# A change to a kernel

A Trainium2 kernel in Tile for eight cores. Each change is traced through the code before it is run; then its result is given, and at the end why.

## The inputs

From the reference program:

~~~python
D_MODEL = 1024
BATCH = 1
SEQ = 2048
DEPTH = 1
CHUNK = 64
Q_BLOCK = 128
EPS = 1e-6
D_MIX = D_MODEL
M_HEADS = 4
M_WIDTH = D_MIX // 2
M_HEAD_DIM = M_WIDTH // M_HEADS
CONV_WIDTH = 4
A_HEADS = 4
A_WIDTH = D_MIX - M_WIDTH
A_HEAD_DIM = A_WIDTH // A_HEADS
A_QK_DIM = A_HEAD_DIM // 2
IN_SIZES = (2 * M_WIDTH, M_WIDTH, M_WIDTH, M_HEADS, M_HEADS, A_WIDTH, A_WIDTH, A_WIDTH)
IN_COLS = sum(IN_SIZES)
IN_SPLITS = tuple(int(s) for s in np.cumsum(IN_SIZES)[:-1])
N_GROUPS = 4
EXPERTS_PER_GROUP = 8
N_EXPERTS = N_GROUPS * EXPERTS_PER_GROUP
TOP_K = 2
D_EXPERT = D_MODEL // 2
MOE_BLOCK = 256
kernel_name = 'hymba_mlstm_diffattn_hmoe_block'
_drawn_inputs = setup_float32
def setup_float32(seed: int = 0) -> dict:
    key = jax.random.key(0)
    ks = jax.random.split(key, 24)
    nrm = jax.random.normal
    f32 = jnp.float32
    L = DEPTH
    gain = lambda k, n: 1.0 + 0.01 * nrm(k, (L, n), f32)
    return {
        'x': nrm(ks[0], (BATCH, SEQ, D_MODEL), f32),
        'norm1_w': gain(ks[1], D_MODEL),
        'w_in': nrm(ks[2], (L, D_MODEL, IN_COLS), f32) * D_MODEL ** -0.5,
        'b_igate': 0.1 * nrm(ks[3], (L, M_HEADS), f32),
        'b_fgate': jnp.linspace(3.0, 6.0, M_HEADS, dtype=f32)[None, :] + 0.1 * nrm(ks[4], (L, M_HEADS), f32),
        'conv_w': nrm(ks[5], (L, CONV_WIDTH, 2 * M_WIDTH), f32) * CONV_WIDTH ** -0.5,
        'conv_b': 0.01 * nrm(ks[6], (L, 2 * M_WIDTH), f32),
        'm_norm_w': gain(ks[7], M_HEAD_DIM),
        'q_norm_w': gain(ks[8], A_QK_DIM),
        'k_norm_w': gain(ks[9], A_QK_DIM),
        'lambda_q1': 0.1 * nrm(ks[10], (L, A_QK_DIM), f32),
        'lambda_k1': 0.1 * nrm(ks[11], (L, A_QK_DIM), f32),
        'lambda_q2': 0.1 * nrm(ks[12], (L, A_QK_DIM), f32),
        'lambda_k2': 0.1 * nrm(ks[13], (L, A_QK_DIM), f32),
        'a_norm_w': gain(ks[14], A_HEAD_DIM),
        'w_out': nrm(ks[15], (L, D_MIX, D_MODEL), f32) * D_MIX ** -0.5,
        'norm2_w': gain(ks[16], D_MODEL),
        'w_group': nrm(ks[17], (L, D_MODEL, N_GROUPS), f32) * D_MODEL ** -0.5,
        'b_group': 0.01 * nrm(ks[18], (L, N_GROUPS), f32),
        'w_expert': nrm(ks[19], (L, D_MODEL, N_EXPERTS), f32) * D_MODEL ** -0.5,
        'b_expert': 0.01 * nrm(ks[20], (L, N_EXPERTS), f32),
        'w_gate': nrm(ks[21], (L, N_EXPERTS, D_MODEL, D_EXPERT), f32) * D_MODEL ** -0.5,
        'w_up': nrm(ks[22], (L, N_EXPERTS, D_MODEL, D_EXPERT), f32) * D_MODEL ** -0.5,
        'w_down': nrm(ks[23], (L, N_EXPERTS, D_EXPERT, D_MODEL), f32) * D_EXPERT ** -0.5,
    }
def setup_float32(seed=0):
    import zlib
    import numpy as np
    out = dict(_drawn_inputs(seed))
    spreads = {}
    factors = {'b_igate': 64.0,
     'conv_b': 4.506,
     'm_norm_w': 3.869,
     'q_norm_w': 5.106,
     'k_norm_w': 4.231,
     'lambda_q1': 5.857,
     'a_norm_w': 4.498,
     'norm2_w': 3.208,
     'b_group': 5.835,
     'b_expert': 4.807}
    for name, (base, spread) in spreads.items():
        noise = np.random.default_rng([zlib.crc32(name.encode()), seed]).standard_normal(out[name].shape)
        drawn = base * np.exp(spread * noise) if base else spread * noise
        out[name] = __import__('jax').numpy.asarray(drawn.astype(out[name].dtype))
    for name, factor in factors.items():
        out[name] = (out[name] * factor).astype(out[name].dtype)
    return out
def setup_inputs():
    return {k: jnp.asarray(v).astype(jnp.bfloat16) for k, v in setup_float32(0).items()}
~~~

## The kernel

This version passes the check below. Parts that the changes do not touch are left out, as marked.

~~~python
import math
from contextlib import ExitStack
import concourse.bass as bass
from concourse import mybir
A = mybir.AluOpType
AF = mybir.ActivationFunctionType
AX = mybir.AxisListType
F32 = mybir.dt.float32
BF = mybir.dt.bfloat16
F16 = mybir.dt.float16
I32 = mybir.dt.int32
U32 = mybir.dt.uint32
GROUPS = [list(range(8))]
# ... lines 14 to 19 left out
def kernel(tc, ins, outs):
    nc = tc.nc
    V, S, G, T = nc.vector, nc.scalar, nc.gpsimd, nc.tensor
# ... lines 23 to 30 left out
    xall = [nc.dram_tensor(f"xall{a}", [1024, 1024], BF, kind="Internal") for a in range(2)]
    pc = [nc.dram_tensor(f"pc{a}", [1024, 1024], BF, kind="Internal") for a in range(2)]
    es = ExitStack()
    with es:
        per = es.enter_context(tc.sbuf_pool(name="per", bufs=1))
        ps = es.enter_context(tc.psum_pool(name="ps", bufs=2))
        sm = es.enter_context(tc.sbuf_pool(name="sm", bufs=2))
        def pst(tag, shape, dt=F32):
            return ps.tile(shape, dt, name="ps_" + tag, tag=tag)
# ... lines 40 to 44 left out
        identh = per.tile([128, 128], F16, name="identh")
# ... lines 46 to 57 left out
        mrow = per.tile([1, 2, 128], F16, name="mrow")
# ... lines 59 to 74 left out
        pB = esB.enter_context(tc.sbuf_pool(name="pB", bufs=1, side="right"))
        esP = ExitStack()
        pP = esP.enter_context(tc.sbuf_pool(name="pP", bufs=1))
        pb2 = esP.enter_context(tc.sbuf_pool(name="pb2", bufs=2))
# ... lines 79 to 87 left out
        vr = per.tile([28, 128], BF, name="vr")
        dma(out=vr[0:8, :], in_=ins["norm1_w"][0].rearrange("(k p) -> k p", p=128))
        wv = ins["w_in"][0].rearrange("(k p) n -> p k n", p=128)
        wA = pP.tile([128, 8, 386], BF, name="wA")
        wG = pP.tile([128, 8, 8], BF, name="wG")
        wB = pP.tile([128, 8, 256], BF, name="wB")
        dma(out=wA[:, :, 0:64], in_=wv[:, :, bass.ds(pid * 64 + 2056, 64)])
        dma(out=wA[:, :, 64:128], in_=wv[:, :, bass.ds(pid * 64 + 2568, 64)])
        dma(out=wG[:], in_=wv[:, :, 2048:2056])
        dma(out=wA[:, :, 130:258], in_=wv[:, :, bass.ds(head * 128 + 3080, 128)])
        dma(out=wA[:, :, 258:322], in_=wv[:, :, bass.ds(pid * 64 + 1024, 64)])
        dma(out=wA[:, :, 322:386], in_=wv[:, :, bass.ds(pid * 64 + 1536, 64)])
# ... lines 100 to 103 left out
        bqk = pP.tile([128, 2, 64], BF, name="bqk")
# ... lines 105 to 115 left out
        bgt = per.tile([128, 2, 4], BF, name="bgt")
        dma(out=bgt[:, 0, :], in_=ins["b_igate"][0].partition_broadcast(128))
        dma(out=bgt[:, 1, :], in_=ins["b_fgate"][0].partition_broadcast(128))
        lamv = pP.tile([128, 4, 64], BF, name="lamv")
        for k, nme in enumerate(["lambda_q1", "lambda_k1", "lambda_q2", "lambda_k2"]):
            dma(out=lamv[:, k, :], in_=ins[nme][0].partition_broadcast(128))
        brb = per.tile([128, 36], BF, name="brb")
        dma(out=brb[:, 0:4], in_=ins["b_group"][0].partition_broadcast(128))
        dma(out=brb[:, 4:36], in_=ins["b_expert"][0].partition_broadcast(128))
        w2b = per.tile([128, 1024], BF, name="w2b")
        dma(out=w2b[:], in_=ins["norm2_w"][0].partition_broadcast(128))
        wrb = per.tile([128, 8, 36], BF, name="wrb")
        dma(out=wrb[:, :, 0:4], in_=ins["w_group"][0].rearrange("(k p) n -> p k n", p=128))
        dma(out=wrb[:, :, 4:36], in_=ins["w_expert"][0].rearrange("(k p) n -> p k n", p=128))
        xo = per.tile([128, 2, 1024], BF, name="xo")
# ... lines 131 to 133 left out
        def load_expert(pool, g, which="gu"):
            for nme, key, dct in (("g", "w_gate", eg), ("u", "w_up", eu)):
                if nme in which:
                    t = pool.tile([128, 8, 512], BF, name=f"e{nme}{g}")
                    dma(out=t[:], in_=ins[key][0][bass.ds(pid + 8 * g, 1)].rearrange("e (k p) f -> p (e k) f", p=128))
                    dct[g] = t
        def load_down(pool, g):
            td = pool.tile([128, 4, 1024], BF, name=f"ed{g}")
            dma(out=td[:], in_=ins["w_down"][0][bass.ds(pid + 8 * g, 1)].rearrange("e (k p) f -> p (e k) f", p=128))
            ed[g] = td
        x1 = [per.tile([128, 1024], F32, name=f"x1{a}") for a in range(2)]
        zt = x1[0][:, 0:512].bitcast(BF)
        V.memset(x1[0][:, 0:512], 0.0)
        vc = per.tile([128, 28], F32, name="vc")
        pv = pst("tp", [128, 28], BF)
        T.transpose(pv[:, 0:8], vr[0:8, :], identb[0:8, 0:8])
        V.tensor_copy(vc[:, 0:8], pv[:, 0:8])
        w1s = per.tile([128, 8], F32, name="w1s")
        V.tensor_scalar(out=w1s[:], in0=vc[:, 0:8], scalar1=32.0, scalar2=None, op0=A.mult)
        cw = per.tile([128, 10], F32, name="cw")
        wan = per.tile([128, 1], F32, name="wan")
        wqk = pP.tile([128, 64], F32, name="wqk")
        lp = pP.tile([128, 2, 64], F32, name="lp")
        lsum = per.tile([128, 2], F32, name="lsum")
        lexp = per.tile([128, 2], F32, name="lexp")
        neglam = per.tile([128, 1], F32, name="neglam")
        gb = per.tile([128, 2], F32, name="gb")
        brt = per.tile([128, 36], F32, name="brt")
        wr = per.tile([128, 8, 36], F32, name="wr")
        def small_vectors():
            pv = pst("tp", [128, 28], BF)
# ... lines 165 to 171 left out
            V.tensor_reduce(out=lsum[:], in_=lp[:], axis=AX.X, op=A.add)
            S.activation(out=lexp[:], in_=lsum[:], func=AF.Exp)
            V.scalar_tensor_tensor(out=neglam[:], in0=lexp[:, 1:2], scalar=-(0.8 - 0.6), in1=lexp[:, 0:1], op0=A.add, op1=A.subtract)
            V.tensor_copy(gb[:].unsqueeze(2), bgt[:, :, bass.ds(head, 1)])
            V.tensor_copy(brt[:], brb[:])
            for kt in range(8):
                G.tensor_scalar(out=wr[:, kt, :], in0=wrb[:, kt, :], scalar1=vc[:, 8 + kt:9 + kt], scalar2=None, op0=A.mult)
        oh8 = pP.tile([8, 4, 128], F16, name="oh8")
        oh8s = pP.tile([8, 4], F32, name="oh8s")
        V.tensor_reduce(out=oh8s[:], in_=identf[0:8, 0:8].rearrange("p (j h) -> p j h", h=2), axis=AX.X, op=A.add)
        V.tensor_copy(oh8[:], oh8s[:].unsqueeze(2).to_broadcast([8, 4, 128]))
        ss = pB.tile([128, 16], F32, name="ss")
        rs = pB.tile([128, 16], F32, name="rs")
        vx = pB.tile([128, 16, 129], F16, name="vx")
        mm = pB.tile([128, 16, 2, 65], F16, name="mm")
        gt = pB.tile([128, 16, 2], F32, name="gt")
        pre = [pP.tile([128, 3 + 2048], F16, name=f"pre{s}") for s in range(2)]
        qkT = [pB.tile([128, 2048], F16, name=f"qkT{s}") for s in range(2)]
        xT, QK, KB, QB, SD, rbs, qks, t4s = [], [], [], [], [], {}, {}, {}
        whi = pP.tile([128, 8, 386], F16, name="whi")
        wlo = pP.tile([128, 8, 130], F16, name="wlo")
        wB16 = pP.tile([128, 8, 256], F16, name="wB16")
        def stage_x(g):
            xTg = pb2.tile([128, 8, 512], BF, name="xT", tag="xT")
            xT.append(xTg)
            for j in range(4):
                i = 4 * g + j
                pt = pst("tp", [128, 8, 128], BF)
                for kt in range(8):
                    T.transpose(pt[:, kt, :], xts[i][:, kt * 128:(kt + 1) * 128], identb[:])
                (V.tensor_copy if j % 2 == 0 else S.copy)(xTg[:, :, j * 128:(j + 1) * 128], pt[:])
                junk = pb2.tile([128, 1024], BF, name="junk", tag="junk")
                S.activation(out=junk[:], in_=xts[i][:], func=AF.Square, accum_out=ss[:, i:i + 1])
            t4 = pb2.tile([128, 4], F32, name="t4", tag="t4", bufs=3)
# ... lines 206 to 208 left out
            rhl = pb2.tile([128, 4, 2], F16, name="rhl", tag="rhl")
# ... lines 210 to 212 left out
        def stage_proj(g):
            xTg = xT[g]
            qk = pb2.tile([128, 4, 130], F32, name="qk", tag="qk")
            qks[g] = qk
            for j in range(4):
                i = 4 * g + j
                pa = pst("mm", [128, 386])
                for kt in range(8):
                    lx = xTg[:, kt, j * 128:(j + 1) * 128]
                    if kt > 0:
                        T.matmul(pa[:, 0:130], lhsT=lx, rhs=wlo[:, kt, :], start=False, stop=False, skip_group_check=True)
                    T.matmul(pa[:], lhsT=lx, rhs=whi[:, kt, :], start=(kt == 0), stop=(kt == 7), skip_group_check=True)
                    if kt == 0:
                        T.matmul(pa[:, 0:130], lhsT=lx, rhs=wlo[:, kt, :], start=False, stop=False, skip_group_check=True)
                S.copy(qk[:, j, :], pa[:, 0:130])
                V.tensor_scalar(out=vx[:, i, 0:128], in0=pa[:, 130:258], scalar1=rs[:, i:i + 1], scalar2=None, op0=A.mult)
                V.tensor_scalar(out=mm[:, i, :, 0:64], in0=pa[:, 258:386].rearrange("p (a f) -> p a f", a=2), scalar1=rs[:, i:i + 1], scalar2=None, op0=A.mult)
            V.tensor_tensor(out=gt[:, 4 * g:4 * g + 4, :], in0=qk[:, :, 128:130], in1=rs[:, 4 * g:4 * g + 4].unsqueeze(2).to_broadcast([128, 4, 2]), op=A.mult)
        def stage_qk(g):
            qk = qks[g]
            qv = qk[:, :, 0:128].rearrange("p j (c f) -> p j c f", c=2)
            sq = pb2.tile([128, 4, 2, 64], F32, name="sq", tag="sq", bufs=1)
            S.activation(out=sq[:], in_=qv, func=AF.Square)
            s8 = pb2.tile([128, 8], F32, name="s8", tag="s8")
            V.tensor_reduce(out=s8[:], in_=sq[:].rearrange("p j c f -> p (j c) f"), axis=AX.X, op=A.add)
            e4 = pb2.tile([128, 4], F32, name="e4", tag="e4")
            V.tensor_scalar(out=e4[:], in0=t4s[g][:], scalar1=64 * EPS, scalar2=None, op0=A.mult)
            V.tensor_tensor(out=s8[:].rearrange("p (j c) -> p j c", c=2), in0=s8[:].rearrange("p (j c) -> p j c", c=2), in1=e4[:].unsqueeze(2).to_broadcast([128, 4, 2]), op=A.add)
            rn = pb2.tile([128, 8], F32, name="rn", tag="rn")
            G.tensor_tensor(out=rn[:], in0=s8[:], in1=mhalf[:, 0:8], op=A.pow)
            rnv = rn[:].rearrange("p (j c) -> p j c", c=2)
            qn = pb2.tile([128, 4, 2, 64], F32, name="qn", tag="qn")
            V.tensor_tensor(out=qn[:], in0=qv, in1=rnv.unsqueeze(3).to_broadcast([128, 4, 2, 64]), op=A.mult)
            qw = pb2.tile([128, 4, 64], F32, name="qw", tag="qw")
            G.tensor_tensor(out=qw[:], in0=qn[:, :, 0, :], in1=wqk[:].unsqueeze(1).to_broadcast([128, 4, 64]), op=A.mult)
            SA = pb2.tile([128, 4, 2, 64], F16, name="SA", tag="SA")
            SB = pb2.tile([128, 4, 2, 64], F16, name="SB", tag="SB")
            SC = pb2.tile([128, 4, 65], F16, name="SC", tag="SC")
            SDg = pB.tile([128, 4, 65], F16, name=f"SD{g}")
            SD.append(SDg)
            S.activation(out=SB[:], in_=qn[:, :, 1, :].unsqueeze(2).to_broadcast([128, 4, 2, 64]), func=AF.Copy, scale=8.0)
            S.activation(out=SA[:, :, 0, :], in_=qw[:], func=AF.Copy, scale=8.0)
# ... lines 255 to 258 left out
            QKg = pB.tile([128, 2, 512], F16, name=f"QK{g}")
            KBg = pB.tile([65, 512], F16, name=f"KB{g}")
            QK.append(QKg); KB.append(KBg)
            pt = pst("tp", [128, 2, 512], F16)
            for j in range(4):
                T.transpose(pt[:, 1, j * 128:(j + 1) * 128], SB[:, j].rearrange("p c f -> p (c f)"), identh[:])
            for j in range(4):
                T.transpose(pt[:, 0, j * 128:(j + 1) * 128], SA[:, j].rearrange("p c f -> p (c f)"), identh[:])
            V.tensor_copy(QKg[:], pt[:])
            pt = pst("tp", [128, 512], F16)
            for j in range(4):
                T.transpose(pt[0:65, j * 128:(j + 1) * 128], SC[:, j, :], identh[:])
            V.tensor_copy(KBg[:], pt[0:65, :])
        def stage_mqk(g):
            rhl = rbs[g]
            prT = pst("tp", [8, 128], F16)
            T.transpose(prT[:], rhl[:].rearrange("p j h -> p (j h)"), identh[:])
            rrow = pb2.tile([8, 128], F16, name="rrow", tag="rrow")
            V.tensor_copy(rrow[:], prT[:])
            prb = pst("mm", [128, 4, 128])
            for j in range(4):
                T.matmul(prb[:, j, :], lhsT=oh8[:, j, :], rhs=rrow[:], start=True, stop=True)
            rb = pb2.tile([128, 512], F32, name="rb", tag="rb")
            S.copy(rb[:], prb[:].rearrange("p a b -> p (a b)"))
            for s in range(2):
                pb = pst("s", [128, 512])
                for kt in range(8):
                    T.matmul(pb[:], lhsT=wB16[:, kt, s * 128:(s + 1) * 128], rhs=xT[g][:, kt, :], start=(kt == 0), stop=(kt == 7))
                pr = pre[s]
                o = 512 * g
                V.tensor_tensor(out=pr[:, 3 + o:3 + o + 512], in0=pb[:], in1=rb[:], op=A.mult)
                y = pb2.tile([128, 512], F32, name="y", tag="y")
                S.activation(out=y[:], in_=pr[:, o:o + 512], func=AF.Identity, scale=cw[:, 4 * s:4 * s + 1], bias=cw[:, 8 + s:9 + s])
                for tp in range(1, 4):
                    V.scalar_tensor_tensor(out=y[:], in0=pr[:, o + tp:o + tp + 512], scalar=cw[:, 4 * s + tp:4 * s + tp + 1], in1=y[:], op0=A.mult, op1=A.add)
# ... lines 294 to 304 stand in the diff
        G.memset(vx[:, :, 128:129], 1.0)
        G.memset(mm[:, :, 0, 64:65], 1.0)
        for s_ in range(2):
            G.memset(pre[s_][:, 0:3], 0.0)
        stage_x(1)
        stage_proj(0)
        small_vectors()
        stage_mqk(0)
        stage_qk(0)
        stage_x(2)
        stage_proj(1)
        stage_mqk(1)
# ... lines 317 to 325 stand in the diff
        pW = es.enter_context(tc.sbuf_pool(name="pW", bufs=1, reuse_waits="tile"))
        pb2 = esB.enter_context(tc.sbuf_pool(name="pa2", bufs=2, side="right", reuse_waits="tile"))
        load_expert(pW, 0)
        load_down(pW, 0)
# ... lines 330 to 334 left out
                dma(out=pc[a][k * 128:(k + 1) * 128, :], in_=zt)
        pM = es.enter_context(tc.sbuf_pool(name="pM", bufs=1))
        pd2 = es.enter_context(tc.sbuf_pool(name="pd2", bufs=2))
        esC = ExitStack()
# ... lines 339 to 344 stand in the diff
        fab = pB.tile([128, 16], F32, name="fab")
        V.scalar_tensor_tensor(out=fab[:], in0=gif[:, 1, :], scalar=-1.0, in1=gif[:, 1, :], op0=A.mult, op1=A.min)
        fe = pB.tile([128, 16], F32, name="fe")
        S.activation(out=fe[:], in_=fab[:], func=AF.Exp)
        fl = pB.tile([128, 16], F32, name="fl")
        S.activation(out=fl[:], in_=fe[:], func=AF.Ln, bias=1.0)
        V.scalar_tensor_tensor(out=gif[:, 1, :], in0=gif[:, 1, :], scalar=0.0, in1=fl[:], op0=A.min, op1=A.subtract)
        pg = pst("tp", [16, 2, 128])
        for k in range(2):
            T.transpose(pg[:, k, :], gif[:, k, :], identf[:])
        gr = pB.tile([16, 2, 128], F32, name="gr")
        V.tensor_copy(gr[:], pg[:])
        R3 = pB.tile([16, 3, 128], F32, name="R3")
        bi = pB.tile([16, 128], F32, name="bi")
        V.tensor_tensor_scan(out=bi[:], data0=gr[:, 1, :], data1=zer16[0:16, :], initial=0.0, op0=A.add, op1=A.add)
        po1 = pst("tp", [16, 1])
        T.matmul(po1[:], lhsT=us[0:16, 0:16], rhs=bi[:, 127:128], start=True, stop=True)
        off = pB.tile([16, 1], F32, name="off")
        V.tensor_copy(off[:], po1[:])
        V.tensor_scalar(out=R3[:, 2, :], in0=bi[:], scalar1=off[:], scalar2=None, op0=A.add)
        V.tensor_tensor(out=R3[:, 0, :], in0=gr[:, 0, :], in1=R3[:, 2, :], op=A.subtract)
        cm = pB.tile([16, 128], F32, name="cm")
        V.tensor_tensor_scan(out=cm[:], data0=R3[:, 0, :], data1=R3[:, 0, :], initial=0.0, op0=A.max, op1=A.max)
        po2 = pst("tp", [1, 16])
        T.matmul(po2[:], lhsT=cm[:, 127:128], rhs=identf[0:16, 0:16], start=True, stop=True)
        mrw = pB.tile([1, 17], F32, name="mrw")
        V.memset(mrw[:, 0:1], 0.0)
        trow = pB.tile([1, 16], F32, name="trow")
        V.tensor_copy(trow[:], po2[:])
        V.tensor_tensor_scan(out=mrw[:, 1:17], data0=trow[:], data1=trow[:], initial=0.0, op0=A.max, op1=A.max)
        po3 = pst("tp", [16, 1])
        T.matmul(po3[:], lhsT=mrw[:, 0:16], rhs=onesf[0:1, 0:1], start=True, stop=True)
        mpc = pB.tile([16, 1], F32, name="mpc")
        V.tensor_copy(mpc[:], po3[:])
        V.tensor_scalar(out=R3[:, 1, :], in0=cm[:], scalar1=mpc[:], scalar2=None, op0=A.max)
        nml = pB.tile([16, 2, 128], F16, name="nml")
        V.tensor_scalar(out=nml[:, 0, :], in0=R3[:, 1, :], scalar1=-1.0, scalar2=None, op0=A.mult)
        V.scalar_tensor_tensor(out=nml[:, 1, :], in0=R3[:, 1, :], scalar=-1.0, in1=nml[:, 0, :], op0=A.mult, op1=A.subtract)
        pbc = pst("tp", [128, 17])
        T.matmul(pbc[:], lhsT=onesf[0:1, :], rhs=mrw[:], start=True, stop=True)
        mbc = pB.tile([128, 17], F32, name="mbc")
        V.tensor_copy(mbc[:], pbc[:])
        pt3 = pst("tp", [128, 3, 16])
        for k in range(3):
            T.transpose(pt3[:, k, :], R3[:, k, :], identf[0:16, 0:16])
        tok = pB.tile([128, 3, 16], F32, name="tok")
        V.tensor_copy(tok[:], pt3[:])
        LSC = -0.5 * math.log(128.0)
        ab = pB.tile([128, 16], F32, name="ab")
        V.tensor_scalar(out=ab[:], in0=tok[:, 0, :], scalar1=LSC, scalar2=None, op0=A.add)
        ge = pB.tile([128, 4, 16], F32, name="ge")
        V.tensor_tensor(out=ge[:, 0, :], in0=tok[:, 0, :], in1=mbc[:, 1:17], op=A.subtract)
        V.scalar_tensor_tensor(out=ge[:, 1, :], in0=mbc[:, 0:16], scalar=LSC, in1=tok[:, 1, :], op0=A.add, op1=A.subtract)
        V.tensor_tensor(out=ge[:, 2, :], in0=mbc[:, 0:16], in1=mbc[:, 1:17], op=A.subtract)
        V.scalar_tensor_tensor(out=ge[:, 3, :], in0=tok[:, 2, :], scalar=-1.0, in1=tok[:, 1, :], op0=A.mult, op1=A.subtract)
        V.tensor_scalar(out=ge[:, 3, :], in0=ge[:, 3, :], scalar1=85.0, scalar2=None, op0=A.min)
# ... lines 401 to 408 stand in the diff
            for j in range(4):
                i = 4 * g + j
                T.transpose(pk[:, j, :], qkT[1][:, i * 128:(i + 1) * 128], identh[:])
            ktok = pb2.tile([128, 4, 128], F16, name="ktok", tag="ktok")
            S.copy(ktok[:], pk[:])
            wvt = pb2.tile([128, 4, 65], F16, name="wvt", tag="wvt")
            V.tensor_tensor(out=wvt[:], in0=mm[:, 4 * g:4 * g + 4, 0, :], in1=gx[:, 0, 4 * g:4 * g + 4].unsqueeze(2).to_broadcast([128, 4, 65]), op=A.mult)
            pu = pst("mm", [128, 4, 65])
            for j in range(4):
                T.matmul(pu[:, j, :], lhsT=ktok[:, j, :], rhs=wvt[:, j, :], start=True, stop=True)
            for j in range(4):
                i = 4 * g + j
                C = pb2.tile([128, 65], F32, name="C", tag="C")
# ... lines 422 to 425 left out
                Ch = pb2.tile([128, 65], F16, name="Ch", tag="Ch", bufs=6)
                S.copy(Ch[:], C[:])
                Chs.append((Ch, C))
            pd = pst("s", [128, 4, 128])
            T.matmul(pd[:].rearrange("p a b -> p (a b)"), lhsT=identb[:], rhs=cmask[:].rearrange("p a b -> p (a b)"), start=True, stop=False, skip_group_check=True)
            for j in range(4):
                for k in range(2):
                    T.matmul(pd[:, j, :], lhsT=oh16[:, 4 * g + j, :], rhs=nml[:, k, :], start=False, stop=(k == 1), skip_group_check=True)
            D = pb2.tile([128, 4, 128], F32, name="D", tag="D", bufs=1)
            for j in range(4):
                S.activation(out=D[:, j, :], in_=pd[:, j, :], func=AF.Exp, bias=ab[:, 4 * g + j:4 * g + j + 1])
            pS = pst("s", [128, 4, 128])
            for j in range(4):
                i = 4 * g + j
                T.matmul(pS[:, j, :], lhsT=qkT[1][:, i * 128:(i + 1) * 128], rhs=qkT[0][:, i * 128:(i + 1) * 128], start=True, stop=True)
            Pm = pb2.tile([128, 4, 128], F16, name="Pm", tag="Pm")
            V.tensor_tensor(out=Pm[:], in0=pS[:], in1=D[:], op=A.mult)
            pn = pst("mm", [128, 4, 65])
            for j in range(4):
                T.matmul(pn[:, j, :], lhsT=Pm[:, j, :], rhs=mm[:, 4 * g + j, 0, :], start=True, stop=True)
            nt = pb2.tile([128, 4, 65], F32, name="nt", tag="nt", bufs=1)
            pi = pst("s", [128, 4, 65])
# ... lines 448 to 453 left out
            ni = pb2.tile([128, 4, 65], F32, name="ni", tag="ni", bufs=1)
            n = 4 - j0
            V.tensor_tensor(out=ni[:, j0:4, :], in0=pi[:, j0:4, :], in1=gx[:, 1, 4 * g + j0:4 * g + 4].unsqueeze(2).to_broadcast([128, n, 65]), op=A.mult)
            V.tensor_tensor(out=nt[:, j0:4, :], in0=pn[:, j0:4, :], in1=ni[:, j0:4, :], op=A.add)
            dn = pb2.tile([128, 4], F32, name="dn", tag="dn")
# ... lines 459 to 461 left out
            rc = pb2.tile([128, 4], F32, name="rc", tag="rc")
            V.reciprocal(rc[:], dn[:])
            tg_ = pb2.tile([128, 4, 64], F32, name="tg", tag="tg", bufs=1)
            S.activation(out=tg_[:], in_=mm[:, 4 * g:4 * g + 4, 1, 0:64], func=AF.Tanh, scale=0.5)
            hh = pb2.tile([128, 4, 64], F32, name="hh", tag="hh", bufs=1)
# ... lines 467 to 514 stand in the diff
        def exchange_in(a):
# ... lines 516 to 522 stand in the diff
            sqa = pC.tile([128, 2, 512], F32, name="sqa", tag="c4", bufs=1)
            S.activation(out=sqa[:, 1].rearrange("p (h f) -> p h f", h=4), in_=of[:], func=AF.Square)
            S.activation(out=sqa[:, 0].rearrange("p (h c f) -> p h c f", h=4, c=2), in_=rv[:, :, :, 128:192], func=AF.Square)
            s8 = pC.tile([128, 8], F32, name="s8c", tag="s8")
            V.tensor_reduce(out=s8[:], in_=sqa[:].rearrange("p a (h f) -> p (a h) f", h=4), axis=AX.X, op=A.add)
            rn = pC.tile([128, 8], F32, name="rnc", tag="rn")
            rsqrt_into(rn[:], s8[:], 1.0 / 128, EPS, 8)
            hc = pC.tile([128, 1024], F16, name="hc", tag="hc", bufs=1)
            V.tensor_tensor(out=hc[:, 0:512].rearrange("p (h c f) -> p h c f", h=4, c=2), in0=rv[:, :, :, 128:192],
# ... lines 532 to 537 stand in the diff
            hT = pC.tile([128, 8, 128], F16, name="hT", tag="hT", bufs=1)
            S.activation(out=hT[:, 0:4, :], in_=pt[:, 0:4, :], func=AF.Copy, scale=vc[:, 26:27])
            V.tensor_scalar(out=hT[:, 4:8, :], in0=pt[:, 4:8, :], scalar1=wan[:], scalar2=None, op0=A.mult)
            for n in range(2):
                px = pst("mm", [128, 512])
                for kt in range(8):
                    T.matmul(px[:], lhsT=hT[:, kt, :], rhs=wo[:, kt, n * 512:(n + 1) * 512], start=(kt == 0), stop=(kt == 7))
                V.tensor_tensor(out=x1[a][:, n * 512:(n + 1) * 512], in0=px[:], in1=xo[:, a, n * 512:(n + 1) * 512], op=A.add)
            s2 = pC.tile([128, 1], F32, name="s2", tag="s2")
            junk = pC.tile([128, 1024], F16, name="junk2", tag="hc", bufs=1)
            S.activation(out=junk[:], in_=x1[a][:], func=AF.Square, accum_out=s2[:])
# ... lines 549 to 554 stand in the diff
                for k in range(4):
                    kt = hf * 4 + k
                    T.transpose(pt[:, k, :], x1[a][:, kt * 128:(kt + 1) * 128], identf[:])
                S.copy(x1T[:, hf * 4:hf * 4 + 4, :], pt[:])
            pl = pst("mm", [128, 36])
            for kt in range(8):
                T.matmul(pl[:], lhsT=x1T[:, kt, :], rhs=wr[:, kt, :], start=(kt == 0), stop=(kt == 7))
            lg = pC.tile([128, 36], F32, name="lg", tag="lg")
            V.scalar_tensor_tensor(out=lg[:], in0=pl[:], scalar=r2[:], in1=brt[:], op0=A.mult, op1=A.add)
# ... lines 564 to 570 left out
            V.tensor_copy(rt[a][:, 0:1], i8[:, 0:1])
# ... lines 572 to 575 left out
            S.activation(out=ee[:], in_=lg[:, 0:4], func=AF.Exp, bias=nm[:], accum_out=sg[:])
            ohg = pC.tile([128, 4], F32, name="ohg", tag="ohg")
            V.tensor_scalar(out=ohg[:], in0=iota8[:, 0:4], scalar1=rt[a][:, 0:1], scalar2=None, op0=A.is_equal)
            el = pC.tile([128, 4, 8], F32, name="el", tag="el")
            V.tensor_tensor(out=el[:], in0=lg[:, 4:36].rearrange("p (g e) -> p g e", g=4), in1=ohg[:].unsqueeze(2).to_broadcast([128, 4, 8]), op=A.mult)
            e8 = pC.tile([128, 8], F32, name="e8", tag="e8")
            V.tensor_reduce(out=e8[:], in_=el[:].rearrange("p g e -> p e g"), axis=AX.X, op=A.add)
# ... lines 583 to 586 left out
            V.tensor_copy(rt[a][:, 1:3], j8[:, 0:2])
            dd = pC.tile([128, 1], F32, name="dd", tag="dd")
            V.tensor_tensor(out=dd[:], in0=t8[:, 1:2], in1=t8[:, 0:1], op=A.subtract)
            S.activation(out=dd[:], in_=dd[:], func=AF.Exp)
            dv = pC.tile([128, 1], F32, name="dv", tag="dv")
            V.scalar_tensor_tensor(out=dv[:], in0=dd[:], scalar=1.0, in1=sg[:], op0=A.add, op1=A.mult)
# ... lines 593 to 605 stand in the diff
        G.iota(val[:, :, :, 0], pattern=[[0, 2], [128, 8]], base=0, channel_multiplier=1, allow_small_or_imprecise_dtypes=True)
        G.memset(val[:, :, :, 3:4], 1.0)
        io7 = pM.tile([128, 4, 7], F32, name="io7")
        G.iota(io7[:], pattern=[[0, 4], [128, 7]], base=128, channel_multiplier=0, allow_small_or_imprecise_dtypes=True)
        def finish_slots(a, psl, nb, pool, sfx=""):
            sv = pool.tile([128, nb, 4], F32, name=f"sv{a}_{nb}{sfx}", tag=f"sv{a}_{nb}{sfx}", bufs=1)
            V.tensor_copy(sv[:], psl[:])
            idx = pool.tile([128, nb], I32, name=f"idx{a}_{nb}{sfx}", tag=f"idx{a}_{nb}{sfx}", bufs=1)
            V.tensor_copy(idx[:], sv[:, :, 0])
            sif = pool.tile([128, nb], F32, name=f"sif{a}_{nb}{sfx}", tag=f"sif{a}_{nb}{sfx}", bufs=1)
            V.tensor_scalar(out=sif[:], in0=sv[:, :, 3], scalar1=-4096.0, scalar2=4096.0, op0=A.mult, op1=A.add)
            sidx = pool.tile([128, nb], I32, name=f"sidx{a}_{nb}{sfx}", tag=f"sidx{a}_{nb}{sfx}", bufs=1)
            V.tensor_tensor(out=sidx[:], in0=sif[:], in1=sv[:, :, 0], op=A.add)
            wsl = pool.tile([128, nb], F32, name=f"wsl{a}_{nb}{sfx}", tag=f"wsl{a}_{nb}{sfx}", bufs=1)
# ... lines 620 to 622 left out
        def dispatch(a):
            mt = lambda name, shape, dt=F32: pM.tile(shape, dt, name=name, tag=name, bufs=1)
            ra = rall[:, a]
# ... lines 626 to 635 left out
            pcu = pst("mm", [128, 2, 32])
# ... lines 637 to 644 left out
            inc_ = mt("inc", [128, 4, 8])
# ... lines 646 to 656 left out
            V.tensor_reduce(out=sl[:], in_=sl4[:].rearrange("p g t -> p t g"), axis=AX.X, op=A.add)
            V.tensor_scalar(out=sl[:], in0=sl[:], scalar1=-1.0, scalar2=None, op0=A.add)
            psl = pst("mm", [128, 4, 4])
            for t in range(8):
                oh = pd2.tile([128, 4 * CAP], F16, name="oh", tag="oh", bufs=2)
                V.tensor_scalar(out=oh[:], in0=iot[:], scalar1=sl[:, t:t + 1], scalar2=None, op0=A.is_equal)
                for sb in range(4):
                    T.matmul(psl[:, sb, :], lhsT=oh[:, sb * 128:(sb + 1) * 128], rhs=va[:, t, :], start=(t == 0 and sb == 0), stop=(t == 7), skip_group_check=True)
            slots = finish_slots(a, psl, 4, pM)
            xg = []
            for g in range(4):
                t = pd2.tile([128, 1024], BF, name="xg", tag="xg", bufs=4)
                G.indirect_dma_start(out=t[:], out_offset=None, in_=xall[a][:, :], in_offset=bass.IndirectOffsetOnAxis(ap=slots[0][:, g:g + 1], axis=0))
                xg.append(t)
            ex = mt(f"ex{a}", [128, 4, 7])
            V.tensor_tensor(out=ex[:], in0=inc_[:, :, 7:8].to_broadcast([128, 4, 7]), in1=io7[:], op=A.is_gt)
            nbx = mt(f"nbx{a}", [128, 4])
            V.tensor_reduce(out=nbx[:], in_=ex[:], axis=AX.X, op=A.add)
# ... lines 675 to 684 left out
            V.tensor_tensor(out=ov[:], in0=pos[:], in1=cbs[:].unsqueeze(2).to_broadcast([128, 4, 8]), op=A.add)
            V.tensor_tensor(out=ov[:], in0=ov[:], in1=ox[:], op=A.mult)
            osl = mt(f"osl{a}", [128, 8])
            V.tensor_reduce(out=osl[:], in_=ov[:].rearrange("p g t -> p t g"), axis=AX.X, op=A.add)
            V.tensor_scalar(out=osl[:], in0=osl[:], scalar1=-1.0, scalar2=None, op0=A.add)
            disp[a] = (slots, xg, nxi, cb, osl)
        def ffn_block(a, xg, wg, wu, wd, sidx, wsl):
            xgT = pd2.tile([128, 8, CAP], BF, name="xgT", tag="xgT")
            pt = pst("tp", [128, 8, 128], BF)
            for kt in range(8):
                T.transpose(pt[:, kt, :], xg[:, kt * 128:(kt + 1) * 128], identb[:])
            V.tensor_copy(xgT[:], pt[:])
            hid = pd2.tile([128, 4, CAP], BF, name="hid", tag="hid")
            pg_ = pst("mm", [128, 4, CAP])
            pu_ = pst("s", [128, 4, CAP])
            for f in range(4):
                for kt in range(8):
                    T.matmul(pg_[:, f, :], lhsT=wg[:, kt, f * 128:(f + 1) * 128], rhs=xgT[:, kt, :], start=(kt == 0), stop=(kt == 7))
                for kt in range(8):
                    T.matmul(pu_[:, f, :], lhsT=wu[:, kt, f * 128:(f + 1) * 128], rhs=xgT[:, kt, :], start=(kt == 0), stop=(kt == 7))
                if f % 2 == 1:
                    fs = slice(f - 1, f + 1)
                    sl_ = pd2.tile([128, 2, CAP], F32, name="sl_", tag="sl_")
                    S.activation(out=sl_[:], in_=pg_[:, fs, :], func=AF.Silu)
                    V.tensor_tensor(out=hid[:, fs, :], in0=pu_[:, fs, :], in1=sl_[:], op=A.mult)
            y = pd2.tile([128, 1024], BF, name="yo", tag="yo")
            for n in range(2):
                py = pst("o", [128, 512])
# ... lines 713 to 716 left out
                else:
                    S.activation(out=y[:, 512:1024], in_=py[:], func=AF.Copy, scale=wsl)
            G.indirect_dma_start(out=pc[a][:, :], out_offset=bass.IndirectOffsetOnAxis(ap=sidx, axis=0), in_=y[:], in_offset=None, bounds_check=1023, oob_is_err=False)
        def ffn(a, g):
            (idx, sidx, wsl), xg = disp[a][0], disp[a][1]
            ffn_block(a, xg[g], eg[g], eu[g], ed[g], sidx[:, g:g + 1], wsl[:, g:g + 1])
        def overflow_slots(a, sls, sfx=""):
            psl = pst("mm", [128, 1, 4])
            for t in range(8):
                oh = pd2.tile([128, 4 * CAP], F16, name="oh", tag="oh", bufs=2)
# ... lines 727 to 733 stand in the diff
            gq = pM.tile([128, 4], F32, name="gq", tag="gq", bufs=1)
            if ctr is None:
                V.tensor_scalar(out=gq[:], in0=disp[a][3][:, 1:5], scalar1=0.0, scalar2=None, op0=A.is_le)
            else:
                V.tensor_scalar(out=gq[:], in0=disp[a][3][:, 1:5], scalar1=128.0, scalar2=ctr, op0=A.mult, op1=A.is_le)
            gf = pM.tile([128, 1], F32, name="gf", tag="gf", bufs=1)
            V.tensor_reduce(out=gf[:], in_=gq[:], axis=AX.X, op=A.add)
            return gf
        def overflow_prep(a):
            _, _, nxi, cb, osl = disp[a]
            slots, xg = overflow_slots(a, osl)
# ... lines 745 to 751 left out
            return slots, xg, si
        def overflow(a, prep):
            _, _, nxi, cb, osl = disp[a]
            (idx, sidx, wsl), xg, si = prep
            sel = nc.values_load(si[0:1, 0:1], min_val=0, max_val=5)
            for arm in tc.Switch(sel, 6):
                if arm == 0:
                    continue
                if arm < 5:
                    g = arm - 1
                    ffn_block(a, xg, eg[g], eu[g], ed[g], sidx[:, 0:1], wsl[:, 0:1])
# ... lines 763 to 766 left out
                with tc.For_i(0, n, 1):
# ... lines 768 to 772 left out
                    (_, sidx2, wsl2), xg2 = overflow_slots(a, sls, "L")
# ... lines 774 to 777 left out
        def ret_in(a):
            rp = [pR.tile([128, 8, 512], BF, name=f"rp{a}{n}", tag=f"rp{n}") for n in range(2)]
            src = pc[a][:, :].rearrange("(s p) d -> p s d", s=8)
            with tc.collective(replica_groups=GROUPS, shared_outs=[rp[0][:], rp[1][:]], sems=2) as cc:
                incs = [cc.remote_dma_broadcast_einops(rp[n][:], src[:, :, n * 512:(n + 1) * 512], remote_sem=cc.sems[n], rearrange="R p S d -> S p R d") for n in range(2)]
                for n in range(2):
                    cc.wait_inc(cc.sems[n], incs[n], acquire=[rp[n][:]])
            return rp
        def ret_out(a, rp):
            fo = [pR.tile([128, 512], BF, name=f"fo{a}{n}", tag=f"fo{n}") for n in range(2)]
            ev = [pR.tile([128, 8, 512], BF, name=f"ev{a}{n}", tag=f"ev{n}") for n in range(2)]
            for n in range(2):
                pf = pst("o", [128, 512])
                for r in range(8):
                    T.matmul(pf[:], lhsT=identb[:], rhs=rp[n][:, r, :], start=(r == 0), stop=(r == 7))
                V.tensor_tensor(out=fo[n][:], in0=pf[:], in1=x1[a][:, n * 512:(n + 1) * 512], op=A.add)
            with tc.collective(replica_groups=GROUPS, shared_outs=[ev[0][:], ev[1][:]], sems=2, stream="ret") as cc:
                incs = [cc.remote_dma_broadcast_einops(ev[n][:], fo[n][:], remote_sem=cc.sems[n], repeat="R p d -> S p R d") for n in range(2)]
                for n in range(2):
# ... lines 797 to 819 stand in the diff
        load_expert(pD, 2, "u")
        load_down(pD, 2)
# ... lines 822 to 845 stand in the diff
        ret_out(1, rp)
~~~

## The check

Each version is built for the chip and then run in the instruction-level simulator with its race detector on. The run must end, and the outputs must be finite and agree with the reference within bounds. A version can fail by a data race, a semaphore race, a deadlock, NaN or inf, wrong values, a read of memory that it has not written, or a refusal by the build. The simulator fills memory that was never written with NaN and refuses most reads of bytes that still belong to an earlier tile. Tile gives a tile its slot at its first write; tiles of one tag take their slots in the order in which the code first writes them, while other ready work may be reordered; a deadlock over slots is found when the kernel is built. The race detector takes semaphore waits and drains, with what follows from them, as order. Queue order serves between TensorE's matmuls and transposes, except in the row-tile case below; on another engine it does not order a compute instruction's write after an earlier compute instruction's read, whatever the distance. It also counts as data races, when nothing orders them, two engines on one PSUM bank and 32-partition quadrant, reads included; two matmuls from different row tiles of one tiling mode into one bank and quadrant; and two Pool instructions in which different Q7 cores both read or both write the same 16 partitions, the cores being counted from each operand's start partition. A wait on an engine's compute instruction covers its earlier compute instructions. Most reads of SBUF or PSUM bytes last written under another tensor's name are refused, padding included.

## Change 1, to the kernel above

~~~diff
--- before.py
+++ after.py
@@ -294,11 +294,60 @@
                 th = pb2.tile([128, 512], F32, name="th", tag="th")
                 S.activation(out=th[:], in_=y[:], func=AF.Tanh)
                 V.scalar_tensor_tensor(out=qkT[s][:, o:o + 512], in0=th[:], scalar=1.0, in1=y[:], op0=A.add, op1=A.mult)
+        snd = [per.tile([128, 8, 192], F16, name=f"snd{a}") for a in range(2)]
+        rcv = [per.tile([128, 8, 192], F16, name="rcv")] * 2
+        QBs = {}
+        def attn_max(g, tag="mm"):
+            nmx = pB.tile([128, 4, 4], F32, name="nmx", tag="nmx", bufs=2)
+            for j in range(4):
+                nch = g + 1
+                for c in range(nch):
+                    w = 512 if c < g else (j + 1) * 128
+                    pS = pst(tag, [128, 512])
+                    if c == g:
+                        T.matmul(pS[:, w - 128:w], lhsT=mrow[:, 0, :], rhs=mrow[:, 1, :], start=True, stop=False, skip_group_check=True)
+                    T.matmul(pS[:, 0:w], lhsT=QK[g][0:64, 0, j * 128:(j + 1) * 128], rhs=QK[c][0:64, 1, 0:w], start=(c < g), stop=True, skip_group_check=True)
+                    V.tensor_reduce(out=nmx[:, j, c:c + 1], in_=pS[:, 0:w], axis=AX.X, op=A.max, negate=True)
+            V.tensor_reduce(out=SD[g][:, :, 64:65], in_=nmx[:, :, 0:g + 1], axis=AX.X, op=A.min)
+            pt = pst("tp", [128, 512], F16)
+            for j in range(4):
+                T.transpose(pt[0:65, j * 128:(j + 1) * 128], SD[g][:, j, :], identh[:])
+            QBg = pB.tile([65, 512], F16, name="QB", tag="QB", bufs=3)
+            V.tensor_copy(QBg[:], pt[0:65, :])
+            QBs[g] = QBg
+        pos_ = {}
+        def attn(g, lo=0, hi=99):
+            QBg = QBs[g]
+            if lo == 0:
+                pos_[g] = [pst("o", [128, 2, 129]) for _ in range(2)]
+            po = pos_[g]
+            nk = 4 * g + 4
+            for kt in range(lo, min(nk, hi)):
+                kg, kj = divmod(kt, 4)
+                q0 = kj * 128 if kg == g else 0
+                w = 512 - q0
+                pS = pst("s", [128, 512])
+                T.matmul(pS[:, 0:w], lhsT=QK[kg][:, 1, kj * 128:(kj + 1) * 128], rhs=QK[g][:, 0, q0:512], start=True, stop=False)
+                T.matmul(pS[:, 0:w], lhsT=KB[kg][:, kj * 128:(kj + 1) * 128], rhs=QBg[:, q0:512], start=False, stop=True)
+                pT = pB.tile([128, 512], F16, name="pT", tag="pT", bufs=3)
+                S.activation(out=pT[:, 0:w], in_=pS[:, 0:w], func=AF.Exp)
+                if kg == g:
+                    V.memset(pT[64:128, 0:64], 0.0)
+                for j in range(q0 // 128, 4):
+                    T.matmul(po[j // 2][:, j % 2, :], lhsT=pT[:, j * 128 - q0:(j + 1) * 128 - q0], rhs=vx[:, kt, :],
+                             start=(kt == 0 and j % 2 == 0), stop=(kt == 4 * g + j), skip_group_check=True)
+            if hi < nk:
+                return
+            rl = pB.tile([128, 4], F32, name="rl", tag="rl", bufs=2)
+            for b in range(2):
+                V.reciprocal(rl[:, 2 * b:2 * b + 2], po[b][:, :, 128])
+                a, t0 = divmod(4 * g + 2 * b, 8)
+                V.tensor_tensor(out=snd[a][:, t0:t0 + 2, 0:128], in0=po[b][:, :, 0:128], in1=rl[:, 2 * b:2 * b + 2].unsqueeze(2).to_broadcast([128, 2, 128]), op=A.mult)
         stage_x(0)
         V.tensor_copy(wA[:, :, 128:129], wG[:, :, bass.ds(head, 1)])
         V.tensor_copy(wA[:, :, 129:130], wG[:, :, bass.ds(head + 4, 1)])
         for kt in range(8):
-            S.activation(out=whi[:, kt, :], in_=wA[:, kt, :], func=AF.Copy, scale=w1s[:, kt:kt + 1])
+            V.tensor_scalar(out=whi[:, kt, :], in0=wA[:, kt, :], scalar1=w1s[:, kt:kt + 1], scalar2=None, op0=A.mult)
             V.scalar_tensor_tensor(out=wlo[:, kt, :], in0=wA[:, kt, 0:130], scalar=w1s[:, kt:kt + 1], in1=whi[:, kt, 0:130], op0=A.mult, op1=A.subtract)
         for kt in range(8):
             G.tensor_scalar(out=wB16[:, kt, :], in0=wB[:, kt, :], scalar1=w1s[:, kt:kt + 1], scalar2=None, op0=A.mult)
@@ -317,9 +366,11 @@
         stage_qk(1)
         stage_x(3)
         stage_proj(2)
+        attn_max(0, "o")
         stage_mqk(2)
         stage_qk(2)
         stage_proj(3)
+        attn_max(1, "o")
         stage_mqk(3)
         stage_qk(3)
         esP.close()
@@ -339,6 +390,8 @@
         pC = esC.enter_context(tc.sbuf_pool(name="pC", bufs=2))
         wo = pC.tile([128, 8, 1024], BF, name="wo", bufs=1)
         dma(out=wo[:], in_=ins["w_out"][0].rearrange("(k p) n -> p k n", p=128))
+        attn_max(2)
+        attn(0)
         gif = pB.tile([128, 2, 16], F32, name="gif")
         for k in range(2):
             V.tensor_scalar(out=gif[:, k, :], in0=gt[:, :, k], scalar1=gb[:, k:k + 1], scalar2=None, op0=A.add)
@@ -401,8 +454,6 @@
         gx = pB.tile([128, 4, 16], F32, name="gx")
         S.activation(out=gx[:], in_=ge[:], func=AF.Exp)
         dump("gx", gx[:], [128, 4, 16]); dump("tok", tok[:], [128, 3, 16])
-        snd = [per.tile([128, 8, 192], F16, name=f"snd{a}") for a in range(2)]
-        rcv = [per.tile([128, 8, 192], F16, name=f"rcv{a}") for a in range(2)]
         Chs = []
         def mlstm(g):
             pk = pst("tp", [128, 4, 128], F16)
@@ -467,48 +518,10 @@
             V.tensor_tensor(out=hh[:], in0=nt[:, :, 0:64], in1=rc[:].unsqueeze(2).to_broadcast([128, 4, 64]), op=A.mult)
             a, b = divmod(4 * g, 8)
             V.scalar_tensor_tensor(out=snd[a][:, b:b + 4, 128:192], in0=tg_[:], scalar=1.0, in1=hh[:], op0=A.add, op1=A.mult)
-        QBs = {}
-        def attn_max(g):
-            nmx = pb2.tile([128, 4, 4], F32, name="nmx", tag="nmx")
-            for j in range(4):
-                nch = g + 1
-                for c in range(nch):
-                    w = 512 if c < g else (j + 1) * 128
-                    pS = pst("mm", [128, 512])
-                    if c == g:
-                        T.matmul(pS[:, w - 128:w], lhsT=mrow[:, 0, :], rhs=mrow[:, 1, :], start=True, stop=False, skip_group_check=True)
-                    T.matmul(pS[:, 0:w], lhsT=QK[g][0:64, 0, j * 128:(j + 1) * 128], rhs=QK[c][0:64, 1, 0:w], start=(c < g), stop=True, skip_group_check=True)
-                    V.tensor_reduce(out=nmx[:, j, c:c + 1], in_=pS[:, 0:w], axis=AX.X, op=A.max, negate=True)
-            V.tensor_reduce(out=SD[g][:, :, 64:65], in_=nmx[:, :, 0:g + 1], axis=AX.X, op=A.min)
-            pt = pst("tp", [128, 512], F16)
-            for j in range(4):
-                T.transpose(pt[0:65, j * 128:(j + 1) * 128], SD[g][:, j, :], identh[:])
-            QBg = pb2.tile([65, 512], F16, name="QB", tag="QB")
-            V.tensor_copy(QBg[:], pt[0:65, :])
-            QBs[g] = QBg
-        def attn(g):
-            QBg = QBs[g]
-            po = [pst("o", [128, 2, 129]) for _ in range(2)]
-            nk = 4 * g + 4
-            for kt in range(nk):
-                kg, kj = divmod(kt, 4)
-                q0 = kj * 128 if kg == g else 0
-                w = 512 - q0
-                pS = pst("s", [128, 512])
-                T.matmul(pS[:, 0:w], lhsT=QK[kg][:, 1, kj * 128:(kj + 1) * 128], rhs=QK[g][:, 0, q0:512], start=True, stop=False)
-                T.matmul(pS[:, 0:w], lhsT=KB[kg][:, kj * 128:(kj + 1) * 128], rhs=QBg[:, q0:512], start=False, stop=True)
-                pT = pb2.tile([128, 512], F16, name="pT", tag="pT", bufs=3)
-                S.activation(out=pT[:, 0:w], in_=pS[:, 0:w], func=AF.Exp)
-                if kg == g:
-                    V.memset(pT[64:128, 0:64], 0.0)
-                for j in range(q0 // 128, 4):
-                    T.matmul(po[j // 2][:, j % 2, :], lhsT=pT[:, j * 128 - q0:(j + 1) * 128 - q0], rhs=vx[:, kt, :],
-                             start=(kt == 0 and j % 2 == 0), stop=(kt == 4 * g + j), skip_group_check=True)
-            rl = pb2.tile([128, 4], F32, name="rl", tag="rl")
-            for b in range(2):
-                V.reciprocal(rl[:, 2 * b:2 * b + 2], po[b][:, :, 128])
-                a, t0 = divmod(4 * g + 2 * b, 8)
-                V.tensor_tensor(out=snd[a][:, t0:t0 + 2, 0:128], in0=po[b][:, :, 0:128], in1=rl[:, 2 * b:2 * b + 2].unsqueeze(2).to_broadcast([128, 2, 128]), op=A.mult)
+        mlstm(0)
+        attn_max(3)
+        attn(1)
+        mlstm(1)
         h2 = [per.tile([128, 1024], BF, name=f"h2{a}") for a in range(2)]
         rt = [per.tile([128, 8], F32, name=f"rt{a}") for a in range(2)]
         rall = per.tile([128, 2, 8, 8], F32, name="rall")
@@ -516,7 +529,8 @@
             with tc.collective(replica_groups=GROUPS, shared_outs=[rcv[a][:]], sems=1) as cc:
                 inc = cc.remote_dma_broadcast_einops(rcv[a][:], snd[a][:], remote_sem=cc.sems[0], rearrange="R p S f -> S p R f")
                 cc.wait_inc(cc.sems[0], inc, acquire=[rcv[a][:]])
-        def phase_c(a):
+        cst = {}
+        def c1(a):
             rv = rcv[a][:].rearrange("p (h c) f -> p h c f", c=2)
             of = pC.tile([128, 4, 128], F32, name="of", tag="of", bufs=1)
             V.scalar_tensor_tensor(out=of[:], in0=rv[:, :, 1, 0:128], scalar=neglam[:], in1=rv[:, :, 0, 0:128], op0=A.mult, op1=A.add)
@@ -532,6 +546,9 @@
                             in1=rn[:, 0:4].unsqueeze(2).unsqueeze(3).to_broadcast([128, 4, 2, 64]), op=A.mult)
             V.tensor_tensor(out=hc[:, 512:1024].rearrange("p (h f) -> p h f", h=4), in0=of[:],
                             in1=rn[:, 4:8].unsqueeze(2).to_broadcast([128, 4, 128]), op=A.mult)
+            cst[a] = hc
+        def c2(a):
+            hc = cst[a]
             pt = pst("tp", [128, 8, 128], F16)
             for kt in range(8):
                 T.transpose(pt[:, kt, :], hc[:, kt * 128:(kt + 1) * 128], identh[:])
@@ -549,6 +566,9 @@
             r2 = pC.tile([128, 1], F32, name="r2", tag="r2")
             rsqrt_into(r2[:], s2[:], 1.0 / 1024, EPS, 1)
             V.scalar_tensor_tensor(out=h2[a][:], in0=x1[a][:], scalar=r2[:], in1=w2b[:], op0=A.mult, op1=A.mult)
+            cst[a] = r2
+        def c3(a):
+            r2 = cst[a]
             x1T = pC.tile([128, 8, 128], F32, name="x1T", tag="c4", bufs=1)
             for hf in range(2):
                 pt = pst("s", [128, 4, 128])
@@ -593,13 +613,15 @@
             V.reciprocal(rt[a][:, 3:4], dv[:])
             V.tensor_tensor(out=rt[a][:, 4:5], in0=rt[a][:, 3:4], in1=dd[:], op=A.mult)
             V.memset(rt[a][:, 5:8], 0.0)
-        def exchange_mid(a):
+        def exchange_h2(a):
             xo_v = xall[a][:, :].rearrange("(r p) d -> p r d", r=8)
-            with tc.collective(replica_groups=GROUPS, shared_outs=[xall[a][:, :], rall[:, a]], sems=2) as cc:
-                i2 = cc.remote_dma_broadcast_einops(rall[:, a], rt[a][:], remote_sem=cc.sems[1], repeat="R p e -> S p R e")
-                i1 = cc.remote_dma_broadcast_einops(xo_v, h2[a][:], remote_sem=cc.sems[0], repeat="R p d -> S p R d")
-                cc.wait_inc(cc.sems[1], i2, acquire=[rall[:, a]])
-                cc.wait_inc(cc.sems[0], i1, acquire=[xall[a][:, :]])
+            with tc.collective(replica_groups=GROUPS, shared_outs=[xall[a][:, :]], sems=1) as cc:
+                inc = cc.remote_dma_broadcast_einops(xo_v, h2[a][:], remote_sem=cc.sems[0], repeat="R p d -> S p R d")
+                cc.wait_inc(cc.sems[0], inc, acquire=[xall[a][:, :]])
+        def exchange_rt(a):
+            with tc.collective(replica_groups=GROUPS, shared_outs=[rall[:, a]], sems=1, stream="rt") as cc:
+                inc = cc.remote_dma_broadcast_einops(rall[:, a], rt[a][:], remote_sem=cc.sems[0], repeat="R p e -> S p R e")
+                cc.wait_inc(cc.sems[0], inc, acquire=[rall[:, a]])
         iot = pM.tile([128, 4 * CAP], F16, name="iot")
         G.iota(iot[:], pattern=[[1, 4 * CAP]], base=0, channel_multiplier=0, allow_small_or_imprecise_dtypes=True)
         val = pM.tile([128, 2, 8, 4], F16, name="val")
@@ -727,7 +749,7 @@
                 V.tensor_scalar(out=oh[:, 0:128], in0=iot[:, 0:128], scalar1=sls[:, t:t + 1], scalar2=None, op0=A.is_equal)
                 T.matmul(psl[:, 0, :], lhsT=oh[:, 0:128], rhs=val[:, a, t, :], start=(t == 0), stop=(t == 7))
             slots = finish_slots(a, psl, 1, pM, sfx)
-            xg = pd2.tile([128, 1024], BF, name="xg5" + sfx, tag="xg" if sfx else "xg5", bufs=4 if sfx else 1)
+            xg = pd2.tile([128, 1024], BF, name="xg5" + sfx, tag="yo" if sfx else "xg5", bufs=2 if sfx else 1)
             G.indirect_dma_start(out=xg[:], out_offset=None, in_=xall[a][:, :], in_offset=bass.IndirectOffsetOnAxis(ap=slots[0][:, 0:1], axis=0))
             return slots, xg
         def block_group(a, ctr):
@@ -797,23 +819,19 @@
                     cc.wait_inc(cc.sems[n], incs[n], acquire=[ev[n][:]])
             for n in range(2):
                 dma(out=out[0, a * 1024:(a + 1) * 1024, n * 512:(n + 1) * 512].rearrange("(r p) d -> p r d", r=8), in_=ev[n][:])
-        attn_max(0)
-        attn_max(1)
-        attn(0)
-        mlstm(0)
-        attn_max(2)
-        attn(1)
-        mlstm(1)
         exchange_in(0)
-        attn_max(3)
         attn(2)
-        phase_c(0)
-        exchange_mid(0)
+        c1(0)
         mlstm(2)
+        c2(0)
+        exchange_h2(0)
         mlstm(3)
+        c3(0)
+        exchange_rt(0)
+        attn(3, 0, 9)
         dispatch(0)
         prep0 = overflow_prep(0)
-        attn(3)
+        attn(3, 9)
         exchange_in(1)
         esB.close()
         pD = es.enter_context(tc.sbuf_pool(name="pD", bufs=1, side="right", reuse_waits="tile"))
@@ -822,24 +840,27 @@
         load_expert(pD, 3)
         load_down(pD, 3)
         ffn(0, 0)
+        c1(1)
         ffn(0, 1)
-        phase_c(1)
-        exchange_mid(1)
+        c2(1)
+        exchange_h2(1)
+        ffn(0, 2)
+        c3(1)
+        exchange_rt(1)
+        ffn(0, 3)
         esC.close()
         for a in range(2):
             dump(f"rcv{a}", rcv[a][:], [128, 8, 192], F16)
             dump(f"x1{a}", x1[a][:], [128, 1024]); dump(f"rt{a}", rt[a][:], [128, 8])
-        ffn(0, 2)
-        ffn(0, 3)
         pR = es.enter_context(tc.sbuf_pool(name="pR", bufs=1, reuse_waits="tile"))
+        dispatch(1)
         overflow(0, prep0)
-        dispatch(1)
         prep1 = overflow_prep(1)
+        rp = ret_in(0)
         ffn(1, 0)
-        rp = ret_in(0)
         ffn(1, 1)
+        ret_out(0, rp)
         ffn(1, 2)
-        ret_out(0, rp)
         ffn(1, 3)
         overflow(1, prep1)
         rp = ret_in(1)
~~~

### Trace

1. The hunks in order.
 - Hunk 1: `snd`, `rcv`, `attn_max` and `attn` move up. `rcv` becomes one tile listed twice. `nmx`, `QB` (3 slots), `pT` and `rl` move from `pb2` to `pB`. `attn` gains `lo`, `hi` and keeps its accumulators in `pos_`. The `whi` cast goes from ScalarE to VectorE.
 - Hunk 2: `attn_max(0, "o")` and `attn_max(1, "o")` run inside the projection phase.
 - Hunk 3: `attn_max(2)` and `attn(0)` run before the gate arithmetic.
 - Hunks 4 and 5: the old definitions go; `mlstm(0)`, `attn_max(3)`, `attn(1)`, `mlstm(1)` follow.
 - Hunks 6 to 8: `phase_c` is split into `c1`, `c2`, `c3`, with `cst` carrying `hc`, then `r2`.
 - Hunk 9: `exchange_mid` becomes `exchange_h2` and `exchange_rt` (stream "rt").
 - Hunk 10: the loop's `xg5L` takes tag "yo", 2 slots.
 - Hunks 11 and 12: the main order changes; `attn(3)` is cut at 9, and `dispatch(1)` precedes `overflow(0, prep0)`.

2. The `whi` cast. `V.tensor_scalar(out=whi[:, kt, :], in0=wA[:, kt, :], scalar1=w1s[:, kt:kt + 1]...)` has a bf16 input, an fp32 pointer scalar and an fp16 output, all in SBUF at partition 0. The Trainium skill on VectorE allows a [P, 1] scalar at its own dtype with fp32 arithmetic inside. `wlo` then subtracts the rounded `whi`, so the high and low parts still sum to the product. This is a same-engine read after write, for which Tile places the wait.

3. Does an early `attn_max` read unwritten data? `attn_max(0, "o")` comes after `stage_qk(0)` and `stage_qk(1)` in the code, so `QK[0]` and `SD[0]` exist. `attn_max(1, "o")` reads `QK[0]`, `QK[1]` and `SD[1]`, also made. `attn_max(2)` follows `stage_qk(2)`. `mrow` is declared before line 59; its writes are in left-out lines, so their place is not shown. `SD[g]` column 64 is written by the min reduce before the transposes. Nothing printed is read early.

4. Pools at those calls. `attn_max` and `attn` no longer name `pb2`, which is rebound after `esP.close()`. `pB` stays open until `esB.close()`, which follows `attn(3, 9)`. No tile of a closed pool is touched.

5. QB slots: 3. QB0, QB1 and QB2 are taken before `attn(0)`; QB3 is first written in `attn_max(3)`, after `attn(0)` in the code. It takes QB0's slot once the last score matmul of `attn(0)` is done, and that matmul needs nothing from QB3. `nmx` is used and freed within each call. `pT` has 3 slots, each freed by its value matmuls.

6. PSUM tag "o", 2 banks. `attn_max(0)` uses 4 tiles in turn (g=0: j=0..3, c=0), each freed by its `tensor_reduce`. `attn_max(1)` uses 8. Only then does `attn(0)` take both slots. For c == g the mask matmul has `start=True` on the last 128 columns, clearing the bank's bits; the score matmul with start False adds there and overwrites columns below. That is the rule on the PSUM page.

7. The split of `attn(3)`. First call: lo=0, kt=0..8, hi=9 < nk=16, return. Second: lo=9, kt=9..15, `po = pos_[3]`, hi=99, normalise. Only kt=0 with even j starts a bank; kt=9 has kg=2, q0=0, start False, so it adds. At kt=15, kj=3, q0=384, only j=3, stop at 4·3+3=15. Can anything between need "o"? `dispatch(0)` shows "mm" only, as does `overflow_slots`; lines 745-751 are left out. `ffn_block`, which uses "o", comes after. No printed line needs a third bank.

8. Shared `rcv`. `exchange_in(1)` makes peers write the buffer that `c1(0)` reads. Can a fast peer overwrite it early? `shared_outs=[rcv[a][:]]` names it as collective output, and a collective has ready signals for which peers wait. `c1(0)` precedes `exchange_in(1)`, so a ready signal that depends on `rcv` being free comes after those reads. `rp0n` and `rp1n` already share one slot per tag over two collectives in the same way. `c1(1)` follows `exchange_in(1)`, and no `c1(0)` read remains. The reads of `rv` all sit in `c1`; `c2` and `c3` read `hc`, `x1` and `r2`.

9. pC slots of one. Tag "hc": hc0 (`c1(0)`), junk0 (`c2(0)`), hc1, junk1. hc0's last readers are the transposes in `c2(0)`, before junk0's Square. Tag "c4": sqa0, x1T0, sqa1, x1T1, each finished before the next. `r2` passes through `cst`, with 2 slots. `c3(1)` precedes `esC.close()`. Every printed name used in `c3` is defined there or in `cst`.

10. Split exchange. `exchange_h2(0)` comes after `c2(0)` writes `h2[0]`; `exchange_rt(0)` after `c3(0)` writes all of `rt[0]`, columns 5:8 included. `dispatch(0)` reads `rall[:, 0]` and `xall[0]` after both acquires. All cores run one program, so collective order agrees on each stream. The extra stream has the form of `stream="ret"`; separate `cc.sems` serve each block.

11. `dispatch(1)` before `overflow(0, prep0)`. Do single-slot tiles of dispatch 0 still live block dispatch 1? `overflow` reads `nxi`, `cb`, `osl` of a=0. `osl{a}` carries `a`, as do `ex{a}`, `nbx{a}` and the `sidx{a}_...` family. The names of `cb` and `nxi` are in lines 675-684, left out; if they lacked `a`, those of `dispatch(1)` would wait for `overflow(0)`. The printed neighbours point the other way. "inc" lacks `a`, but no printed overflow line reads it.
 The "xg" tag: four tiles of a=1 reuse slots after `ffn(0, 0..3)`, all earlier in the code. Left on "xg", the loop tile would have waited for `ffn(1, 0)`, after `overflow(0)`; "yo" removes that.

12. Tag "yo", 2 slots, in the loop. xg5L takes one slot; `y` in `ffn_block` the other. xg5L's last readers are the transposes, which do not wait on `y`; `y` is freed by its scatter. Shape and dtype match. prep0's `xg5` has its own tag, and prep1 follows `overflow(0)`. No cycle.

13. Return path. `ret_in(0)` follows `ffn(0, *)` and `overflow(0)`, which scatter into `pc[0]`. `ret_out(0, rp)` precedes `ret_in(1)`, so the `rp` slots free up. `x1[0]` is not rewritten.

14. Space. `pB` gains 2·64 + 3·1024 + 3·1024 + 2·32 = 6336 bytes (`rl` padded to 32); `per` loses 3072 for the second `rcv`; `pa2` loses 2·64 + 2·1024 + 3·1024 + 2·32 = 5312. The later phase shrinks by 2048. The projection phase grows by 3264; its total cannot be formed with tiles left out.

15. Forecast. No printed line gives a certain fault. The remaining risks are the unseen name of `cb`, then space in the projection phase. The riskiest new access is the second remote write into the shared `rcv`, closed by `shared_outs=[rcv[a][:]]` after `c1(0)`. A pass is expected.

Verdict before the run: it passes the check (chance of passing: 77 in 100).

### Result

The version passed the check.

## Why change 1 passed

A near version deadlocked:

~~~text
concourse.bass_interp.DeadlockException: Deadlock detected!
Tile xg5L_3663 (needed by I-3191, BassTileSwitchBlock from kernel.py::779) is waiting for a slot of tag 'xg' of pool 'pd2' (bufs=4); all of that tag's slots are held by xg_3142, xg_3146, xg_3150, xg_3154.
If the tiles on a line above must be live at the same time, raise bufs= for their tag or give some of them another tag.
Core 0, ins I-4085, InstTensorScalarPtr from kernel.py::749 deadlocked waiting for instruction I-3651, InstTensorScalarPtr from kernel.py::749 to start in instruction I-4085
[cut]
~~~

From that version to this one:

~~~diff
--- before.py
+++ after.py
@@ -750,5 +750,5 @@
                 T.matmul(psl[:, 0, :], lhsT=oh[:, 0:128], rhs=val[:, a, t, :], start=(t == 0), stop=(t == 7))
             slots = finish_slots(a, psl, 1, pM, sfx)
-            xg = pd2.tile([128, 1024], BF, name="xg5" + sfx, tag="xg" if sfx else "xg5", bufs=4 if sfx else 1)
+            xg = pd2.tile([128, 1024], BF, name="xg5" + sfx, tag="yo" if sfx else "xg5", bufs=2 if sfx else 1)
             G.indirect_dma_start(out=xg[:], out_offset=None, in_=xall[a][:, :], in_offset=bass.IndirectOffsetOnAxis(ap=slots[0][:, 0:1], axis=0))
             return slots, xg
~~~

The easiest place to break was moving `dispatch(1)` ahead of `overflow(0, prep0)`. `dispatch` gathers four `xg` tiles on tag "xg", `bufs=4`. For a=1 they are read only by `ffn(1, 0)` to `ffn(1, 3)`, which the code writes after `overflow(0, prep0)`. While the switch of `overflow(0, prep0)` runs, all four slots can therefore be taken.

Near version: its loop tile `xg5L` also had tag "xg". The message says `xg5L_3663`, needed by the `BassTileSwitchBlock` I-3191, waits for a slot of 'xg' and that `xg_3142`, `xg_3146`, `xg_3150` and `xg_3154` hold all four. These are the gathers of `dispatch(1)`: tiles of one tag are first written in code order, so before `xg5L` the four slots have passed from the `dispatch(0)` tiles, which the earlier `ffn(0, 0)` to `ffn(0, 3)` release, to those of `dispatch(1)`. The switch waits for a slot that only later code frees.

The passing version has `tag="yo" if sfx else "xg5", bufs=2 if sfx else 1`. In the printed code tag "yo" otherwise holds only `y` of `ffn_block`, same shape and dtype. `xg5L` is last read by the transposes of `ffn_block` inside the loop, and `y` by its scatter, so neither waits for code after the switch. The rule, from the message and the code: a tile inside a switch must not need a slot that is released only by later instructions that wait for the switch.

The trace in hindsight. Steps 11 and 12 decided it. Step 11 states the near version's fault before any run: left on "xg", the tile "would have waited for `ffn(1, 0)`, after `overflow(0)`". A false claim, in step 9: "Every printed name used in `c3` is defined there or in `cst`". `x1`, `identf`, `wr`, `brt`, `iota8` and `rt` come from the enclosing kernel; all are made before `c3` is called, so the conclusion stands.

Step 11 on `cb` and `nxi`, step 7 on lines of `overflow_prep`, step 12 on the loop's use of `xg2`, and step 3 on where `mrow` is written rest on left-out lines. The pass settles them for this build in the simulator, with the projection-phase space that step 14 left open. Shared `rcv` raised no race there; on the chip this is not run.

To carry over. When a dispatch is moved ahead of a switch that itself allocates tiles, list which live tiles hold each tag's slots until after the switch; a tile inside the switch needs a tag with enough slots to spare, or one whose holders are all released without later code that waits for the switch.
